# A change to a kernel

A Trainium2 kernel in raw Bass. Each change is traced through the code before it is run; then its result is given, and at the end why.

## The inputs

From the reference program:

~~~python
D_MODEL = 1024
BATCH = 1
SEQ = 256
DEPTH = 2
DEC_BATCH = 1
DEC_SEQ = 64
PAST_LEN = 128
CHUNK = 64
Q_BLOCK = 128
HEAD_DIM = 64
MIX_WIDTH = D_MODEL
H_MEM = 4
MEM_WIDTH = H_MEM * HEAD_DIM
SELF_WIDTH = MIX_WIDTH - MEM_WIDTH
H_A = SELF_WIDTH // (2 * HEAD_DIM)
H_B = SELF_WIDTH // HEAD_DIM
N_MEM = 256
N_BUCKETS = 32
REL_MAX_DIST = 128
D_FF = ((8 * D_MODEL // 3 + 127) // 128) * 128
N_A = DEPTH // 2
N_B = DEPTH - N_A
EPS = 1e-6
NEG_INF = -1e30
SCALE = HEAD_DIM ** -0.5
kernel_name = 'yoco_diff_fox_streaming_step'
~~~

The reference program's inputs, by name, type and shape:

~~~text
x_prompt: float32 [1, 256, 1024]
x_sample: float32 [1, 64, 1024]
mem_prompt: float32 [1, 256, 1024]
cache_a_k: float32 [1, 1, 128, 6, 2, 64]
cache_a_v: float32 [1, 1, 128, 6, 128]
cache_b_k: float32 [1, 128, 12, 64]
cache_b_v: float32 [1, 128, 12, 64]
cache_b_logf: float32 [1, 128, 12]
cache_mem_k: float32 [2, 1, 256, 4, 64]
cache_mem_v: float32 [2, 1, 256, 4, 64]
rel_table: float32 [32, 6]
g_ffn1: float32 [2, 1024]
w_ffn1_in: float32 [2, 1024, 5632]
w_ffn1_out: float32 [2, 2816, 1024]
g_attn: float32 [2, 1024]
g_ffn2: float32 [2, 1024]
w_ffn2_in: float32 [2, 1024, 5632]
w_ffn2_out: float32 [2, 2816, 1024]
w_out: float32 [2, 1024, 1024]
g_mem: float32 [2, 1024]
w_mkv: float32 [2, 1024, 512]
g_qm: float32 [2, 64]
g_km: float32 [2, 64]
w_in_a: float32 [1, 1024, 2560]
g_qa: float32 [1, 64]
g_ka: float32 [1, 64]
lam_q1: float32 [1, 64]
lam_k1: float32 [1, 64]
lam_q2: float32 [1, 64]
lam_k2: float32 [1, 64]
g_sub: float32 [1, 128]
w_in_b: float32 [1, 1024, 1024]
g_qb: float32 [1, 64]
g_kv: float32 [1024]
w_kv: float32 [1024, 1548]
b_f: float32 [12]
g_kb: float32 [64]
~~~

## The kernel

This version passes the check below. Parts that the changes do not touch are left out, as marked.

~~~python
import math
from contextlib import ExitStack
import concourse.bass as bass
import numpy as np
from concourse import mybir
F32 = mybir.dt.float32
F32R = mybir.dt.float32r
ALU = mybir.AluOpType
ACT = mybir.ActivationFunctionType
AX = mybir.AxisListType
P = 128
D = 1024
# ... lines 13 to 15 left out
ROWS_P, ROWS_S, PAST, N_MEM = 256, 64, 128, 256
R = ROWS_P + ROWS_S
HD = 64
H_A, H_B, H_MEM = 6, 12, 4
N_BUCKETS = 32
# ... lines 21 to 24 left out
BLK = KD * 256
# ... lines 26 to 45 left out
NORM = {"in0": 0, "mkv0": 1, "pa": 2, "in1": 3, "kv": 4, "pb": 5, "in3": 6}
HNORM = {"mkv0": (0, 2, 0), "mkv1": (1, 2, 2), "pa_k": (2, 6, 4), "pa_q": (3, 6, 10), "pa_m": (4, 2, 16),
         "sub": (5, 6, 18), "kv": (6, 6, 24), "pb_m": (7, 2, 30), "pb_q": (8, 6, 32)}
# ... lines 49 to 62 stand in the diff
    at, table = 0, {}
    for name, n in sizes:
        table[name] = (at, n)
        at += n
    return table, at
# ... lines 68 to 79 left out
        heads.append(dict(kind="fox", tile=t, q=[t] * 5, segs=CHUNKED,
                          turn=[(0, 0, 0), (128, 0, 128), (256, 0, 256), (384, 1, 0),
                                (512, 0, 384), (640, 1, 128), (768, 1, 256), (896, 1, 384)],
                          turned=(512, 512)))
    memory.append(dict(kind="mem_s", tile=6, q=[6, 7], segs=[(4, 0, 0, 0, 256), (4, 1, 0, 512, 256)],
                       turn=[(0, 0, 0), (128, 1, 0), (512, 0, 128), (640, 1, 128)], turned=(256, 256)))
    for t in (6, 7):
        memory.append(dict(kind="mem", tile=t, q=[t] * 4,
                           segs=[(c, c // 2, 256 * (c % 2), 256 * c, 256) for c in range(4)],
                           turn=[(0, 0, 0), (128, 1, 0), (256, 0, 128), (384, 1, 128),
                                 (512, 0, 256), (640, 1, 256), (768, 0, 384), (896, 1, 384)],
                           turned=(512, 512)))
# ... lines 92 to 99 left out
EW = 1024
DEC = 832
DEC_HI = 640
def encoder_kernel(nc, a):
    ctx = ExitStack()
    with ctx:
        def sb(name, shape, dt=F32, where=ctx):
            return where.enter_context(nc.sbuf_tensor(name, shape, dt))
        def sem(name):
            return ctx.enter_context(nc.semaphore(name))
# ... lines 110 to 123 left out
        with ExitStack() as region:
            sb("below", [P, 14 * R], F32, region)
            dec = sb("dec", [P, DEC], F32R, region)
        qk = sb("qk", [P, 14, R])
        vT = sb("vT", [P, 6, R])
        mixhi = sb("mixhi", [P, KD, R], F32R)
        mixlo = sb("mixlo", [P, KD, R], F32R)
        with ExitStack() as region:
            sb("beneath", [P, 8 * R], F32, region)
            memt = sb("memt", [P, KD, N_MEM], F32, region)
        with ExitStack() as region:
            sb("under", [P, 4 * 640], F32, region)
        qz = sb("qz", [P, 8, 5, P])
        rt0, rt1, rt2 = sb("rt0", [P, R]), sb("rt1", [P, R]), sb("rt2", [P, R])
        with ExitStack() as region:
            turns = sb("turns", [P, DEC + DEC_HI], F32R, region)
        with ExitStack() as region:
            gate = sb("gate", [P, 2, R], F32, region)
# ... lines 142 to 146 left out
            sq = sb("sq", [P, 2, R], F32, region)
            wf = sb("wf", [P, WF], F32, region)
        pt = sb("pt", [P, 2, EW])
# ... lines 150 to 155 stand in the diff
        hsq_lo = sb("hsq_lo", [P, 2, R], F32R)
        with ExitStack() as region:
            memhi = sb("memhi", [P, KD, N_MEM], F32R, region)
            memlo = sb("memlo", [P, KD, N_MEM], F32R, region)
        with ExitStack() as region:
            bias8 = sb("bias8", [P, H_A, 256], F32, region)
        kbT = sb("kbT", [P, 6, R])
# ... lines 163 to 169 left out
        kmT = sb("kmT", [P, 2, 2, N_MEM])
# ... lines 171 to 189 left out
        rc = sb("rc", [P, 2, 5])
        lf = sb("lf", [P, 3, H_B])
        lf8 = sb("lf8", [P, 4, H_B])
# ... lines 193 to 198 stand in the diff
        OB = ctx.enter_context(nc.psum_tensor("outs", [P, 1024], F32))
        MS, HS = OB[:, 0:512], OB[:, 512:1024]
        def part(array, offsets, name):
# ... lines 202 to 206 left out
        def out_tile_of(t):
            return qk[:, t if t < 6 else t + 6, :]
        def tile_a(j):
# ... lines 210 to 215 stand in the diff
        hi_ready = [sem(f"hi_ready{s}") for s in range(2)]
        lo_ready = [sem(f"lo_ready{s}") for s in range(2)]
        half_used = sem("half_used")
        acc_ready = sem("acc_ready")
        acc_free = sem("acc_free")
# ... lines 221 to 231 left out
        hr_ready = sem("hr_ready")
        aux_ready = sem("aux_ready")
        aux_free = sem("aux_free")
# ... lines 235 to 292 left out
        d_cache_a = sem("d_cache_a")
        d_cache_b = sem("d_cache_b")
# ... lines 295 to 300 stand in the diff
        weights = {"mkv0": a["w_mkv"][0:2], "mkv1": a["w_mkv"][2:4], "pa": a["w_in_a"], "pb": a["w_in_b"],
                   "kv": a["w_kv"], "wo0": a["w_out"][0:4], "wo1": a["w_out"][4:8],
                   "in0": a["w_ffn1_in"][0:22], "in1": a["w_ffn2_in"][0:22],
                   "in2": a["w_ffn1_in"][22:44], "in3": a["w_ffn2_in"][22:44],
                   "out0": a["w_ffn1_out"][0:16], "out1": a["w_ffn2_out"][0:16],
# ... lines 306 to 308 left out
        def _(sp):
            def load_pair(stage, i, n):
                size = block_size(stage)
                for s in range(2):
                    if not isinstance(n, int) or n >= 1:
                        sp.wait_ge(lo_ready[s], n)
# ... lines 315 to 317 left out
            def load_stage(stage, first=0, end=None):
                end = end or dict((q[0], q[1]) for q in STAGES)[stage]
                if end - first > 1:
                    with sp.Fori(first, end) as i:
                        load_pair(stage, i, PAIR0[stage] + i)
                else:
                    load_pair(stage, first, PAIR0[stage] + first)
            stores = [0]
            def store(dst, src):
                sp.dma_start(dst, src).then_inc(d_out, 16)
                stores[0] += 1
            x_v = a["xT"]
            for q, (k0, k1) in enumerate(START):
                own = slice(256 * k0, 256 * k1)
                sp.dma_start(x[:, k0:k1], x_v[:, k0:k1]).then_inc(d_x[q], 16)
# ... lines 333 to 337 left out
            sp.wait_ge(piece_lo, 3)
            sp.dma_start(raw[0][:, 0:BLK // 2], weights["in0"][2][:, 0:BLK // 2]).then_inc(d_third, 16)
            sp.wait_ge(lo_ready[0], 1)
            sp.dma_start(raw[0][:, BLK // 2:BLK], weights["in0"][2][:, BLK // 2:BLK]).then_inc(landed[0], 16)
            sp.wait_ge(lo_ready[1], 1)
            sp.dma_start(raw[1][:], weights["in0"][3]).then_inc(landed[1], 16)
            sp.dma_start(memt[:], a["memT"]).then_inc(d_mem, 16)
# ... lines 345 to 365 stand in the diff
            store(a["o_avT"].rearrange("(k p) r -> p k r", p=P), vT[:])
            load_stage("in1")
            sp.wait_ge(av_done, NU)
            sp.dma_start(ckT[:], a["cbkT"].rearrange("(k p) r -> p k r", p=P)).then_inc(d_cache_b, 16)
            sp.dma_start(cv[:], a["cbv"]).then_inc(d_cache_b, 16)
            sp.dma_start(cmk[:], a["cmkT"][1].rearrange("(k p) r -> p k r", p=P)).then_inc(d_cache_b, 16)
            sp.dma_start(cmv[:], a["cmv"][1].rearrange("(k p) r -> p k r", p=P)).then_inc(d_cache_b, 16)
            sp.dma_start(wf[:], a["wf"]).then_inc(d_cache_b, 16)
            load_stage("out1")
            load_stage("kv")
            load_stage("in2", 0, 1)
# ... lines 377 to 383 stand in the diff
            store(a["o_lf"][128:256], lf[:, 1])
            store(a["o_lf"][256:320], lf[64:128, 2])
            load_stage("out2")
            load_stage("pb")
# ... lines 388 to 391 left out
            for q, end in ((0, 2), (2, 4), (4, 6), (6, 7), (7, 8)):
                sp.wait_ge(acc_free, TILE0["out3"] + end)
                store(y_v[:, q:end], x[:, q:end])
            sp.wait_ge(d_out, 16 * stores[0])
        @block.tensor
        def _(pe):
# ... lines 398 to 417 left out
            def head_stat(hn, j, w):
                idx, s_n, s0 = HNORM[hn]
                if j == 0 and hn in IN_MS:
                    pe.wait_ge(r_ready, NORM[hn[0:2]] + 1)
                if j == 0 and HEAD_FREE[hn] >= 1:
                    pe.wait_ge(hr_ready, HEAD_FREE[hn])
# ... lines 424 to 430 left out
            def wait_aux(f):
                if f >= 2:
                    pe.wait_ge(aux_free, f - 1)
            def head_broadcast(hn, f0, w, tiles=None):
                idx, s_n, _ = HNORM[hn]
                pe.wait_ge(hr_ready, idx + 1)
                for n, j in enumerate(range(s_n) if tiles is None else tiles):
                    wait_aux(f0 + n)
                    mm(aux[(f0 + n) % 2][:, 0:w], pair_of(j), rs[:, 0:w], start=True, stop=True
                       ).then_inc(aux_ready, 1)
# ... lines 441 to 452 left out
            def projection(stage, w, groups, tiles, xin=(xhi, xlo), norm_at=0, after=None, before=None, within=None):
                n0, t0, x0 = PAIR0[stage], TILE0[stage], XN0[stage]
                for j in range(tiles):
                    if before:
                        before(j)
                    pair, slot, col = j // 4, (j // 2) % 2, j % 2
                    halves = stage == "mkv1" and j == 0
                    if halves:
                        pe.wait_ge(mkv_half, 1)
                    elif col == 0:
                        pe.wait_ge(lo_ready[slot], n0 + pair + 1)
                    wait_acc(t0 + j)
                    each = None
                    if j == 0:
                        def each(k):
                            pe.wait_ge(xn_lo, x0 + k + 1)
                            if halves and k == KD // 2:
                                pe.wait_ge(lo_ready[slot], n0 + pair + 1)
                    if within and j == tiles - 1:
                        each = within
                    if stage == "kv" and j == tiles - 1:
                        for first in (True, False):
                            last = product(banks[(t0 + j) % 4][:, 0:w], slot, col, 256, range(KD), KD,
                                           lambda k: xin[0][:, k, 0:w], lambda k: xin[1][:, k, 0:w], first, not first,
                                           part=range(4) if first else range(4, KD))
                            last.then_inc(kv_half if first else acc_ready, 1)
                    else:
                        product(banks[(t0 + j) % 4][:, 0:w], slot, col, 256, range(KD), KD,
                                lambda k: xin[0][:, k, 0:w], lambda k: xin[1][:, k, 0:w], True, True, each
                                ).then_inc(acc_ready, 1)
                    if j == norm_at and stage in NORM:
                        row_norm(stage, w)
                    for hn, first, lag in groups:
                        if 0 <= j - lag - first < HNORM[hn][1]:
                            head_stat(hn, j - lag - first, w)
                    if after:
                        after(j)
# ... lines 490 to 553 left out
            def ffn_out(stage, after=None):
                n0, t0 = PAIR0[stage], TILE0[stage]
                h0 = {"out0": 0, "out1": KF, "out2": 2 * KF, "out3": 3 * KF}[stage]
                def body(i, first):
                    for q in range(2):
                        for slot in range(2):
                            pe.wait_ge(lo_ready[slot], n0 + 2 * i + q + 1)
                            if slot == 0:
                                wait_acc(t0 + 2 * i + q, 2)
                            each = None
                            if first and q == 0:
                                def each(k, slot=slot):
                                    pe.wait_ge(hl_ready, h0 + slot * (KF // 2) + k + 1)
                            last = product(banks[q][:, 0:R], slot, 0, P,
                                           range(slot * (KF // 2), KF), KF // 2,
                                           lambda k: hhi[:, k, :], lambda k: hlo[:, k, :],
                                           slot == 0, slot == 1, each)
                            last.then_inc(acc_ready if slot else half_used, 1)
                        if after:
                            after(2 * i + q)
                body(0, True)
                if after:
                    for i in range(1, 4):
                        body(i, False)
                else:
                    with pe.Fori(1, 4) as i:
                        body(i, False)
            def attention(layer):
# ... lines 582 to 627 left out
                def turns_of(i):
                    unit, u = units[i], u0 + i
                    diff = unit["kind"] == "diff"
                    for n, (at, b, to) in enumerate(unit["turn"]):
                        half = len(unit["turn"]) // 2
# ... lines 633 to 655 left out
                def values(i):
# ... lines 657 to 672 left out
                    elif unit["kind"] == "mem":
                        for c in range(2):
                            for h in range(2):
                                at = (t - 6) * P + h * HD
                                last = mm(OB[two[h], 0:256], vm[:, layer, c, at:at + HD], weights_of(512 * c, 4, h),
                                          start=c == 0, stop=c == 1)
                    elif unit["kind"] == "fox":
                        for v, out, lo, n, start, stop in ((vrow[:, 0], 0, 0, 4, True, False), (vrow[:, 1], 2, 4, 2, False, True),
                                                           (cv, 4, 6, 1, True, False), (vrow[:, 2], 4, 7, 1, False, True)):
                            for h in range(2):
                                at = t * P + h * HD
# ... lines 684 to 845 left out
            def left_mkv(d):
# ... lines 847 to 849 left out
                st = f"mkv{layer}"
                if d == 0:
                    head_stat("mkv1", 0, N_MEM)
                    head_stat("mkv1", 1, N_MEM)
# ... lines 854 to 861 stand in the diff
            projection("mkv1", N_MEM, [], 4, after=stats_mkv0)
            ffn_out("out0", left_mkv)
            aux_by = [[AUX0["pa_q4"] + 1] + [AUX0["pa_q4"] + 2] * 2 + [AUX0["pa_m"] + 1] + [AUX0["kv"]] * 5,
# ... lines 865 to 867 left out
            def before_pa(j):
                if j == 19:
                    pe.wait_ge(acc_free, TILE0["pa"] + 18)
                    pe.wait_ge(aux_free, AUX0["pa_q"] + 1)
# ... lines 872 to 875 left out
            def within_pa(k):
                if k == 4:
                    turn_slot(AUX0["pa_v"] + 2, vT, [(v, 2 * P, 64, v * P) for v in range(4)])
# ... lines 879 to 886 stand in the diff
                    turn_slot(AUX0["pa_v"] + 4, vT, [(4 + v, 2 * P, 64, v * P) for v in range(2)])
                    head_broadcast("pa_q", AUX0["pa_q4"], R, [4])
            projection("pa", R, [("pa_k", 0, 2), ("pa_q", 6, 2)], 20, after=after_pa, before=before_pa,
# ... lines 890 to 894 left out
            def forget_gates(j):
                if j != 11:
                    return
                wait_aux(AUX0["kv"])
# ... lines 899 to 904 left out
                last.then_inc(aux_ready, 1)
            projection("kv", R, [("kv", 0, 2)], 12, before=forget_gates)
            def tail_kv(i, j):
                f = AUX0["kv"] + 1
                if i == 1 and j < 3:
                    if j == 0:
                        pe.wait_ge(acc_free, TILE0["kv"] + 12)
# ... lines 912 to 914 left out
                if i == 1 and j == 3:
                    f += 6
                    wait_aux(f)
                    for c, lo in enumerate((0, 128, 192)):
# ... lines 919 to 926 stand in the diff
                if j != 1:
                    return
                f = AUX0["dec"]
                pe.wait_ge(lf_ready, 1)
                pe.wait_ge(d_turns, 16)
                def add(out, chunk, at, w, first, last):
# ... lines 933 to 938 left out
                add(aux[f % 2][:, 192:384], 1, DEC, 192, False, True).then_inc(aux_ready, 1)
# ... lines 940 to 944 left out
                add(aux[f % 2][:, 256:448], 2, DEC + 448, 192, False, True).then_inc(aux_ready, 1)
            def before_pb(j):
                if j == 7:
                    pe.wait_ge(acc_free, TILE0["pb"] + 6)
                    pe.wait_ge(aux_free, AUX0["pb_m"] + 2)
# ... lines 950 to 961 left out
        def _(act):
# ... lines 963 to 966 left out
            def split_hi(slot, n, size, used_sem, used):
                act.wait_ge(landed[slot], 16 * n + 16)
                if used_sem is not None:
# ... lines 970 to 972 left out
            def split_half(stage, q):
                slot, half = q // 2, slice(q % 2 * BLK // 2, (q % 2 + 1) * BLK // 2)
# ... lines 975 to 979 left out
            def inverse_root(src, np_, w, out_sem, n, tmp=(rt0, rt1, rt2)):
# ... lines 981 to 983 left out
                nc.scalar.activation(t2_, src, ACT.Ln, bias=epsc[0:np_, :]).then_inc(root, 1)
# ... lines 985 to 996 left out
            def head_root(hn, w, **tmp):
                idx, s_n, s0 = HNORM[hn]
# ... lines 999 to 1004 stand in the diff
                    act.wait_ge(hstat, s - 1)
                nc.scalar.activation(hsq_hi[:, s % 2, 0:w], src, ACT.Square).then_inc(hsq_ready, 1)
            def input_hi(src, dst, gname, k):
                nc.scalar.activation(dst, src, ACT.Identity,
                                     scale=gain[:, GAIN[gname] + k:GAIN[gname] + k + 1]).then_inc(xn_hi, 1)
            def stream_square(g, k, src, w):
                if g or k >= 2:
                    act.wait_ge(ssum_step, KD * g + k - 1)
                nc.scalar.activation(sq[:, k % 2, 0:w], src, ACT.Square).then_inc(sq_ready, 1)
            def projection(stage, w, groups, tiles, dst, roots_at, late_split=False, early_split=False,
                           after=None, before=None):
                n0, t0 = PAIR0[stage], TILE0[stage]
                nxt = block_size(NEXT[stage])
                if early_split:
                    split_hi(0, n0 + 1, nxt, acc_ready, t0 + 2)
                if stage in NORM:
                    row_norm(stage, w)
                for j in range(tiles):
                    if before:
                        before(j)
                    pair, slot, col = j // 4, (j // 2) % 2, j % 2
                    if col == 1 and not (late_split and j >= tiles - 3) and not (early_split and j == 1) and not (
                            stage == "kv" and j == tiles - 1):
                        size = BLK if pair < tiles // 4 - 1 else nxt
                        split_hi(slot, n0 + pair + 1, size, acc_ready, t0 + j + 1)
                    for hn, first in groups:
                        if 0 <= j - first < HNORM[hn][1]:
                            act.wait_ge(acc_free, t0 + j + 1)
                            head_square(hn, j - first, dst(j), w)
                    if j in roots_at:
                        head_root(roots_at[j], w)
                    if after:
                        after(j)
# ... lines 1038 to 1063 left out
            def ffn_out(stage, gname, xn, after=None):
                n0, t0 = PAIR0[stage], TILE0[stage]
                def body(i, size):
                    for q in range(2):
                        d = 2 * i + q
                        nsz = size if (size is not None and q == 1) else BLK_OUT
                        if nsz:
                            split_hi(0, n0 + d + 1, nsz, half_used, hu0[stage] + d + 1)
                        last = isinstance(i, int) and d == 7
                        if nsz and not last:
                            split_hi(1, n0 + d + 1, nsz, acc_ready, t0 + d + 1)
                        if xn:
                            act.wait_ge(ssum_step, KD * NORM[xn] + d - 1)
                            act.wait_ge(acc_free, t0 + d + 1)
                            settle()
                            nc.scalar.activation(xhi[:, bass.ds(d, 1), :], x[:, bass.ds(d, 1), :],
                                                 ACT.Identity, scale=gain[:, bass.ds(GAIN[gname] + d, 1)]
                                                 ).then_inc(xn_hi, 1)
                            nc.scalar.activation(sq[:, q, :], x[:, bass.ds(d, 1), :].rearrange("p o r -> p (o r)"),
                                                 ACT.Square).then_inc(sq_ready, 1)
                        if nsz and last:
                            split_hi(1, n0 + d + 1, nsz, acc_ready, t0 + d + 1)
                if after:
                    for i in range(3):
                        body(i, None)
                        after(2 * i + 1)
                else:
                    with act.Fori(0, 3) as i:
                        body(i, None)
                body(3, block_size(NEXT[stage]) if stage in NEXT else 0)
# ... lines 1094 to 1104 left out
            def attention(layer):
# ... lines 1106 to 1144 left out
                def out_copy(i):
                    unit, u = units[i], u0 + i
                    act.wait_ge(av_done, u + 1)
                    if unit["kind"] == "mem_s":
                        dst, o = qk[:, 12:14, ROWS_P:R], OB[:, 0:P].rearrange("p (c r) -> p c r", c=2)
                    else:
                        w = R if unit["kind"] == "fox" else ROWS_P
                        dst, o = out_tile_of(unit["tile"])[:, 0:w], OB[:, 0:w]
# ... lines 1153 to 1254 left out
            act.wait_ge(acc_ready, TILE0["mkv0"])
            for k in range(KD):
                input_hi(memt[:, k, :], xhi[:, k, 0:N_MEM], "mem1", k)
# ... lines 1258 to 1267 stand in the diff
                exps_a()
                f = AUX0["pa_v"] + 2
                act.wait_ge(aux_free, f)
# ... lines 1271 to 1277 stand in the diff
            ffn_in("in1")
            ffn_out("out1", "kv", "kv")
# ... lines 1280 to 1286 stand in the diff
                    act.wait_ge(acc_ready, TILE0["kv"] + 12)
                input_hi(x[:, k, :], xhi[:, k, :], "ffn1_1", k)
            split_hi(1, PAIR0["in2"], BLK, acc_ready, TILE0["in2"])
# ... lines 1290 to 1299 left out
            def decays_hi(j):
# ... lines 1301 to 1303 left out
                for q, (lo, w) in enumerate(((0, 384), (384, 448))):
                    f = AUX0["dec"] + q
                    act.wait_ge(aux_ready, f + 1)
                    nc.scalar.activation(dec[0:H_B, lo:lo + w], aux[f % 2][0:H_B, 0:w], ACT.Copy
                                         ).then_inc(dec_hi, 1)
            projection("pb", R, [("pb_m", 0), ("pb_q", 2)], 8, tile_b, {3: "pb_m"}, True,
                       after=decays_hi, before=lambda j: exps_b() if j == 7 else None)
# ... lines 1311 to 1315 left out
        def _(dve):
            tt, stt, ts = nc.vector.tensor_tensor, nc.vector.scalar_tensor_tensor, nc.vector.tensor_scalar
# ... lines 1318 to 1328 left out
            def split_half(stage, q):
                slot, half = q // 2, slice(q % 2 * BLK // 2, (q % 2 + 1) * BLK // 2)
# ... lines 1331 to 1345 left out
            def row_norm(stage, w):
                v, half = newton(MS[:, 0:w], P, w, (rt0, rt1, rt2))
                stt(out=r[:, 0:w], in0=v, scalar=-3.0, in1=half, op0=ALU.add, op1=ALU.mult).then_inc(r_ready, 1)
                dve.wait_ge(r_ready, NORM[stage] + 1)
            def head_root(hn, w, tmp=(rt0, rt1, rt2)):
# ... lines 1351 to 1364 stand in the diff
                    last = stt(out=qz[half, t, :, HD * e:HD * e + HD],
                               in0=src[half, :].rearrange("p (c r) -> p c r", c=5), scalar=g[half, :],
                               in1=scale[half, 0:R].rearrange("p (c r) -> p c r", c=5), op0=ALU.mult, op1=ALU.mult)
                last.then_inc(used, 1)
            def take_slot(f, dst, n, at, w):
                dve.wait_ge(aux_ready, f + 1)
                nc.vector.tensor_copy(dst, aux[f % 2][0:n, at:at + w]).then_inc(aux_free, 1)
# ... lines 1372 to 1382 left out
            def query_tile(f, src, t, name):
                dve.wait_ge(aux_ready, f + 1)
                query_blocks(src, t, hgain(name), aux[f % 2])
            def input_lo(src, at, k, w, lo=xlo, hi=xhi):
                stt(out=lo[:, k, 0:w], in0=src, scalar=gain[:, at:at + 1], in1=f32(hi[:, k, 0:w]),
                    op0=ALU.mult, op1=ALU.subtract).then_inc(xn_lo, 1)
# ... lines 1389 to 1392 left out
            def projection(stage, w, tiles, dst, roots_at, late_split=False, after=None, early_split=False,
                           before=None):
                n0, t0 = PAIR0[stage], TILE0[stage]
                nxt = block_size(NEXT[stage])
                if early_split:
                    dve.wait_ge(hi_ready[0], n0 + 2)
                    tt(wlo[0][:, 0:nxt // 2], raw[0][:, 0:nxt // 2], f32(whi[0][:, 0:nxt // 2]), ALU.subtract
                       ).then_inc(mkv_half, 1)
                if stage in NORM:
                    row_norm(stage, w)
                for j in range(tiles):
                    pair, slot, col = j // 4, (j // 2) % 2, j % 2
                    if before:
                        before(j)
                    dve.wait_ge(acc_ready, t0 + j + 1)
                    tt(dst(j), banks[(t0 + j) % 4][:, 0:w], r[:, 0:w],
                       ALU.mult).then_inc(acc_free, 1)
                    if early_split and j == 0:
                        tt(wlo[0][:, nxt // 2:nxt], raw[0][:, nxt // 2:nxt], f32(whi[0][:, nxt // 2:nxt]), ALU.subtract
                           ).then_inc(lo_ready[0], 1)
                    if after:
                        after(j)
                    if col == 1 and not (late_split and j >= tiles - 3) and not (early_split and j == 1) and not (
                            stage == "kv" and j == tiles - 1):
                        split_lo(slot, n0 + pair + 1, BLK if pair < tiles // 4 - 1 else nxt)
                    if j in roots_at:
                        head_root(roots_at[j], w)
# ... lines 1420 to 1455 left out
            def ffn_out(stage, gname, xn, after=None):
                n0, t0 = PAIR0[stage], TILE0[stage]
                def body(i, size):
                    for q in range(2):
                        d = 2 * i + q
                        nsz = BLK_OUT if (size is None or q == 0) else size
                        if nsz:
                            split_lo(0, n0 + d + 1, nsz)
                        dve.wait_ge(acc_ready, t0 + d + 1)
                        xd = x[:, bass.ds(d, 1), :]
                        stt(out=xd, in0=banks[q][:, 0:R].unsqueeze(1), scalar=0.5, in1=xd,
                            op0=ALU.mult, op1=ALU.add).then_inc(acc_free, 1)
                        last = isinstance(i, int) and d == 7
                        if nsz and not last:
                            split_lo(1, n0 + d + 1, nsz)
                        if xn:
                            dve.wait_ge(xn_hi, XN0[xn] + d + 1)
                            stt(out=xlo[:, bass.ds(d, 1), :], in0=xd, scalar=gain[:, bass.ds(GAIN[gname] + d, 1)],
                                in1=f32(xhi[:, bass.ds(d, 1), :]), op0=ALU.mult, op1=ALU.subtract
                                ).then_inc(xn_lo, 1)
                        if nsz and last:
                            split_lo(1, n0 + d + 1, nsz)
                        if after:
                            after(d)
                if after:
                    for i in range(3):
                        body(i, None)
                else:
                    with dve.Fori(0, 3) as i:
                        body(i, None)
                body(3, block_size(NEXT[stage]) if stage in NEXT else 0)
# ... lines 1487 to 1499 left out
            def attention(layer):
                units, u0 = UNITS[layer], NU * layer
                def maxima(i, bank):
# ... lines 1503 to 1508 left out
                    for n, (c, b, at, to, keys) in enumerate(unit["segs"]):
# ... lines 1510 to 1512 left out
                        if unit["kind"] == "diff":
                            add = bias8[:, unit["tile"], low:low + keys]
                        elif unit["kind"] == "fox":
                            add = causal[:, low:low + keys]
                        else:
                            add = zero[:, 0:1].broadcast_to([P, keys])
# ... lines 1519 to 1522 left out
                def invert(i, bank, scaled=False):
# ... lines 1524 to 1534 left out
                    for n in own:
                        _, _, _, at, keys = unit["segs"][n]
# ... lines 1537 to 1550 left out
                def copy_second(i):
# ... lines 1552 to 1555 left out
                    if unit["kind"] == "diff":
                        dst, src = pt[:, u % 2, 256:512], aux[1][:, 0:256]
                    else:
                        w = unit["turned"][1]
                        dst, src = pt[:, u % 2, 512:512 + w], aux[1][:, 0:w]
                    nc.vector.tensor_copy(dst, src).then_inc(pt_second, 1)
                def out_tile(i):
# ... lines 1563 to 1565 left out
                    if unit["kind"] == "mem_s":
                        dst, o = qk[:, 12:14, ROWS_P:R], OB[:, 0:P].rearrange("p (c r) -> p c r", c=2)
                    else:
                        w = R if unit["kind"] in ("fox", "diff") else ROWS_P
                        dst, o = out_tile_of(t)[:, 0:w], OB[:, 0:w]
# ... lines 1571 to 1688 left out
            def hgain(name):
                return gain[:, HGAIN[name]:HGAIN[name] + 1]
            def memory_in(i):
                if i == 0:
                    inputs_lo("mkv0", "mem0", lambda k: memt[:, k, :], N_MEM, memlo, memhi)
                if i == 1:
                    dve.wait_ge(trel_ready, 1)
                    ts(trel[:], HS[0:H_A, 0:NREL + 1], 1.0 / SCALE, None, ALU.mult).then_inc(bias_in, 1)
                if i == 2:
                    dve.wait_ge(d_const, CONST)
                    tt(lamt[:, 0, :], lamv[:, 0, :], lamv[:, 1, :], ALU.mult)
                    link(tt(lamt[:, 1, :], lamv[:, 2, :], lamv[:, 3, :], ALU.mult))
                    nc.vector.tensor_reduce(lam[:, 0:2], lamt[:], AX.X, ALU.add).then_inc(lam_sum, 1)
            ffn_in("in0", lambda i: memory_in(i - 1) if i else None)
            inputs_lo("mkv1", "mem1", lambda k: memt[:, k, :], N_MEM)
# ... lines 1704 to 1709 stand in the diff
                st = f"mkv{layer}"
                if d == 0:
# ... lines 1712 to 1719 stand in the diff
                    nc.vector.memset(vrow[64:128, 2, :], 0.0)
                    dve.wait_ge(lam_exp, 1)
                    link(tt(lam[:, 0:1], lam[:, 3:4], lam[:, 2:3], ALU.subtract))
# ... lines 1723 to 1728 left out
            ffn_out("out0", "attn_0", "pa", left_mkv)
            link(tt(idd[:], ident[:, 0:HD], ident[:, HD:P], ALU.add))
            link(ts(idd[:], idd[:], lam[:, 1:2], None, ALU.mult))
# ... lines 1732 to 1740 stand in the diff
                        query_tile(AUX0["pa_q"] + q, qk[:, q, :], q, "qa")
                if j == 18:
                    maxima_a()
                    for c in range(2):
                        take_slot(AUX0["pa_v"] + c, vrow[:, c, 0:512], P, 0, 512)
            def before_last(j):
# ... lines 1747 to 1750 left out
                dve.wait_ge(aux_free, f + 3)
                dve.wait_ge(aux_ready, f + 4)
                nc.vector.tensor_copy(vrow[:, 0:2, 512:768], aux[(f + 3) % 2][:, 0:512].rearrange("p (c v) -> p c v", c=2)
                                      ).then_inc(aux_free, 1)
            projection("pa", R, 20, tile_a, {8: "pa_k", 14: "pa_q"}, True, after_pa, before=before_last)
# ... lines 1756 to 1764 left out
            projection("kv", R, 12, lambda j: kbT[:, j, :] if j < 6 else vT[:, j - 6, :], {7: "kv"},
                       before=lambda j: inputs_lo("in2", "ffn1_1", lambda k: x[:, k, :], R, tiles=range(4)) if j == 11 else None)
# ... lines 1767 to 1769 left out
            dve.wait_ge(aux_ready, AUX0["kv"] + 1)
            link(nc.vector.tensor_copy(zT, gates[32:32 + H_B, 0:R]))
            link(tt(zT, gates[0:H_B, 0:R], zT, ALU.add))
            tt(zT, zT, r[0:H_B, :], ALU.mult).then_inc(aux_free, 1)
            def tail_kv(i, j):
# ... lines 1775 to 1780 left out
                if i == 1 and j == 3:
                    f += 6
                    dve.wait_ge(aux_ready, f + 1)
                    for c in range(3):
                        last = tt(lz[:, c, :], aux[f % 2][:, 16 * c:16 * c + H_B], bfb[:], ALU.add)
                    last.then_inc(aux_free, 1)
                    dve.wait_ge(aux_free, f + 1)
                    stt(out=lt[:, 0], in0=lz[:], scalar=-1.0, in1=lz[:], op0=ALU.mult, op1=ALU.max).then_inc(lf_step, 1)
                if i == 2 and j == 0:
# ... lines 1790 to 1796 stand in the diff
                    link(nc.vector.reciprocal(rec, rec))
                    link(ts(poly, u, 1 / 5, -1 / 4, ALU.mult, ALU.add))
                    for c in (1 / 3, -1 / 2, 1.0):
                        link(tt(poly, poly, u, ALU.mult))
# ... lines 1801 to 1816 left out
            def decays_lo(j):
                if j != 3:
                    return
                for q, (lo, w) in enumerate(((0, 384), (384, 448))):
                    f = AUX0["dec"] + q
                    dve.wait_ge(dec_hi, q + 1)
                    tt(dec[32:32 + H_B, lo:lo + w], aux[f % 2][0:H_B, 0:w], f32(dec[0:H_B, lo:lo + w]), ALU.subtract
                       ).then_inc(aux_free, 1)
            def after_pb(j):
                decays_lo(j)
                if j == 5:
                    for q in range(2):
                        dve.wait_ge(aux_ready, AUX0["pb_m"] + q + 1)
# ... lines 1830 to 1832 left out
            projection("pb", R, 8, tile_b, {3: "pb_m"}, True, after_pb,
                       before=lambda j: inverse_b() if j == 7 else None)
# ... lines 1835 to 1981 left out
def _t5_bucket(rel):
    half = N_BUCKETS // 2
# ... lines 1984 to 2032 left out
    for at in (0, 32):
# ... lines 2034 to 2036 left out
        gate = [_blocks(a[n + "_in"][q][:, 0:D_FF], 256) for q in range(2)]
# ... lines 2038 to 2084 left out
~~~

## The check

Each version is built for the chip and then run in the instruction-level simulator with its race detector on. The run must end, and the outputs must be finite and agree with the reference within bounds. A version can fail by a data race, a semaphore race, a deadlock, NaN or inf, wrong values, a read of memory that it has not written, or a refusal by the build. The simulator fills memory that was never written with NaN and refuses most reads of bytes that still belong to an earlier tile.

## Change 1, to the kernel above

~~~diff
--- before.py
+++ after.py
@@ -49,14 +49,15 @@
 IN_MS = ("pa_q", "pb_m")
 HEAD_FREE = {"mkv0": 0, "mkv1": 1, "pa_k": 2, "pa_q": 2, "pa_m": 3, "sub": 5, "kv": 6, "pb_m": 7, "pb_q": 7}
 AUX0 = {"mkv0": 0}
-AUX0["mkv1"] = AUX0["mkv0"] + 2 + 2
-AUX0["pa_k"] = AUX0["mkv1"] + 2 + 2
-AUX0["pa_q"] = AUX0["pa_k"] + 6
+AUX0["mkv1"] = AUX0["mkv0"] + 2
+AUX0["pa_q"] = AUX0["mkv1"] + 2
 AUX0["pa_v"] = AUX0["pa_q"] + 4
 AUX0["pa_q4"] = AUX0["pa_v"] + 5
 AUX0["pa_m"] = AUX0["pa_q4"] + 2
 AUX0["kv"] = AUX0["pa_m"] + 2
-AUX0["dec"] = AUX0["kv"] + 1 + 6 + 1 + 6
+AUX0["dec"] = AUX0["kv"] + 1 + 6 + 1
+ROWS = {"mkv0": (0, 2, N_MEM), "mkv1": (1, 2, N_MEM), "pa_k": (2, 6, R), "kv": (3, 6, R)}
+SCALED = {"mkv0": 0, "mkv1": 2, "pa_k": 4, "kv": 10}
 AUX0["pb_m"] = AUX0["dec"] + 2
 WF = KD * HD + HD
 def offsets(sizes):
@@ -150,6 +151,7 @@
         ew0 = sb("ew0", [P, EW])
         dg = sb("dg", [P, 2, 5, HD])
         idd = sb("idd", [P, HD])
+        spread_rows = pt[:].rearrange("p a b -> p (a b)")
         hsq = sb("hsq", [P, R])
         ew = [ew0[:], ew12[:, 0], ew12[:, 1]]
         hsq_hi = sb("hsq_hi", [P, 2, R], F32R)
@@ -193,6 +195,7 @@
         lf8_hi = sb("lf8_hi", [P, 3 * H_B + P], F32R)
         lf8_lo = sb("lf8_lo", [P, 3 * H_B + P], F32R)
         zT = qk[0:H_B, 13, :]
+        rows_out = nc.dram_tensor("rows_out", [4, 12, R], F32, kind="Internal").ap()
         scratch = nc.dram_tensor("bias_scratch", [64, H_A, NREL + 1], F32, kind="Internal").ap()
         banks = [ctx.enter_context(nc.psum_tensor(f"bank{i}", [P, 512], F32)) for i in range(6)]
         aux = [banks[4], banks[5]]
@@ -210,6 +213,10 @@
             return qk[:, 6 + j, :] if j < 6 else qk[:, j - 6, :] if j < 12 else vT[:, j - 12, :] if j < 18 else qk[:, j - 6, :]
         def tile_b(j):
             return qk[:, 6 + j, :] if j < 2 else qk[:, j - 2, :]
+        def row_tile(hn, j):
+            n, tiles, w = ROWS[hn]
+            at = 512 * n if n < 2 else 0
+            return spread_rows[:, at + j * w:at + (j + 1) * w]
         def pair_of(column):
             return spread[:, column * P:(column + 1) * P]
         landed = [sem(f"landed{s}") for s in range(2)]
@@ -295,6 +302,9 @@
         d_scratch = sem("d_scratch")
         d_bias = sem("d_bias")
         d_out = sem("d_out")
+        d_rows_out = sem("d_rows_out")
+        d_rows = sem("d_rows")
+        k_scaled = sem("k_scaled")
         const_loads = [(select, a["select"]), (late, a["late"]), (hot, a["hot"]), (table, a["table"]),
                        (lamv, a["lamv"])]
         CONST = 16 * len(const_loads)
@@ -345,21 +355,24 @@
             load_stage("in0", 2)
             load_stage("mkv0")
             load_stage("mkv1")
-            load_stage("out0", 0, 4)
-            for layer in range(2):
+            load_stage("out0", 0, 5)
+            def store_memory(layer):
                 st = f"mkv{layer}"
-                sp.wait_ge(aux_free, AUX0[st] + 4)
+                sp.wait_ge(k_scaled, SCALED[st] + 2)
+                sp.wait_ge(aux_free, AUX0[st] + 2)
                 store(a["o_mkT"][layer].rearrange("(k p) r -> p k r", p=P), kmT[:, layer])
                 store(a["o_mv"][layer].rearrange("(k p) r -> p k r", p=P), vm[:, layer])
-                if layer == 0:
-                    load_stage("out0", 4, 6)
+            store_memory(0)
+            load_stage("out0", 5, 6)
             sp.dma_start(ckT[:], a["cakT"].rearrange("(k p) r -> p k r", p=P)).then_inc(d_cache_a, 16)
             sp.dma_start(cv[:], a["cav"]).then_inc(d_cache_a, 16)
             load_stage("out0", 6, 7)
             sp.dma_start(cmk[:], a["cmkT"][0].rearrange("(k p) r -> p k r", p=P)).then_inc(d_cache_a, 16)
             sp.dma_start(cmv[:], a["cmv"][0].rearrange("(k p) r -> p k r", p=P)).then_inc(d_cache_a, 16)
             load_stage("out0", 7)
-            load_stage("pa")
+            load_stage("pa", 0, 1)
+            store_memory(1)
+            load_stage("pa", 1)
             load_stage("wo0")
             sp.wait_ge(aux_free, AUX0["kv"])
             store(a["o_akT"].rearrange("(k p) r -> p k r", p=P), qk[:, 6:12])
@@ -377,7 +390,7 @@
             sp.wait_ge(acc_free, TILE0["kv"] + 12)
             store(a["o_bvT"].rearrange("(k p) r -> p k r", p=P), vT[:])
             load_stage("in2", 1)
-            sp.wait_ge(aux_free, AUX0["dec"])
+            sp.wait_ge(k_scaled, SCALED["kv"] + 6)
             store(a["o_bkT"].rearrange("(k p) r -> p k r", p=P), kbT[:])
             sp.wait_ge(lf_ready, 1)
             store(a["o_lf"][0:128], lf[:, 0])
@@ -854,8 +867,6 @@
                 if d % 2 == 0:
                     pe.wait_ge(acc_free, TILE0[st] + 4)
                     turn_values(AUX0[st], vmT[:, 2 * layer:2 * layer + 2], 2, [(0, P), (P, P)])
-                else:
-                    head_broadcast(st, AUX0[st] + 2, N_MEM)
             ffn_in("in0", stats=biases)
             pe.wait_ge(bias_in, 1)
             projection("mkv0", N_MEM, [], 4, xin=(memhi, memlo))
@@ -879,8 +890,6 @@
                 if k == 6:
                     turn_slot(AUX0["pa_v"] + 3, vT, [(4 + v, c * P, P, (2 * c + v) * P) for c in range(2) for v in range(2)])
             def after_pa(j):
-                if 11 <= j < 14:
-                    head_broadcast("pa_k", AUX0["pa_k"] + 2 * j - 22, R, [2 * j - 22, 2 * j - 21])
                 if 16 <= j < 18:
                     head_broadcast("pa_q", AUX0["pa_q"] + 2 * j - 32, R, [2 * j - 32, 2 * j - 31])
                 if j == 19:
@@ -919,8 +928,6 @@
                         last = nc.tensor.transpose(aux[f % 2][:, 16 * c:16 * c + H_B], zT[:, lo:lo + P],
                                                    ident[0:H_B, 0:H_B])
                     last.then_inc(aux_ready, 1)
-                if i == 2 and j < 3:
-                    head_broadcast("kv", f + 7 + 2 * j, R, [2 * j, 2 * j + 1])
             ffn_in("in2", tail_kv)
             ffn_out("out2")
             def decays(j):
@@ -999,6 +1006,17 @@
                 act.wait_ge(hstat, s0 + s_n)
                 src = MS if hn in IN_MS else HS
                 inverse_root(src[0:64, 0:w], 64, w, hr_ready, idx + 1, **tmp)
+            def rows_to_memory(hn):
+                n, tiles, w = ROWS[hn]
+                act.wait_ge(hr_ready, HNORM[hn][0] + 1)
+                act.dma_start(rows_out[n, 0:2 * tiles, 0:w], rt0[0:2 * tiles, 0:w]).then_inc(d_rows_out, 16)
+            def rows_from_memory(hn):
+                n, tiles, w = ROWS[hn]
+                act.wait_ge(d_rows_out, 16 * (n + 1))
+                for e in range(2):
+                    src = bass.AP(rows_out.tensor, (12 * n + e) * R, [[0, HD], [2 * R, tiles], [1, w]])
+                    dst = spread_rows[HD * e:HD * e + HD, 512 * n if n < 2 else 0:(512 * n if n < 2 else 0) + tiles * w]
+                    act.dma_start(dst.rearrange("p (t r) -> p t r", t=tiles), src).then_inc(d_rows, 16)
             def head_square(hn, j, src, w):
                 s = HNORM[hn][2] + j
                 if s >= 2:
@@ -1258,10 +1276,26 @@
             projection("mkv0", N_MEM, [("mkv0", 0)], 4, lambda j: kmT[:, 0, j, :], {}, early_split=True)
             act.wait_ge(lam_sum, 1)
             nc.scalar.activation(lam[:, 2:4], lam[:, 0:2], ACT.Exp).then_inc(lam_exp, 1)
-            projection("mkv1", N_MEM, [("mkv1", 0)], 4, lambda j: kmT[:, 1, j, :], {1: "mkv0"})
-            ffn_out("out0", "attn_0", "pa", lambda d: head_root("mkv1", N_MEM) if d == 1 else None)
+            projection("mkv1", N_MEM, [("mkv1", 0)], 4, lambda j: kmT[:, 1, j, :], {1: "mkv0"},
+                       after=lambda j: rows_to_memory("mkv0") if j == 3 else None)
+            def memory_rows(d):
+                if d == 1:
+                    rows_from_memory("mkv0")
+                    head_root("mkv1", N_MEM)
+                if d == 3:
+                    rows_to_memory("mkv1")
+                if d == 5:
+                    rows_from_memory("mkv1")
+            ffn_out("out0", "attn_0", "pa", memory_rows)
             exps_a, attention_a = attention(0)
             exps_b, attention_b = attention(1)
+            def key_rows(hn):
+                def after(j):
+                    if j == 9:
+                        rows_to_memory(hn)
+                    if j == 10:
+                        rows_from_memory(hn)
+                return after
             def before_last(j):
                 if j != 19:
                     return
@@ -1271,7 +1305,7 @@
                 act.wait_ge(aux_ready, f + 1)
                 nc.scalar.activation(vrow[0:64, 2, 0:512], aux[f % 2][0:64, 0:512], ACT.Copy).then_inc(aux_free, 1)
             projection("pa", R, [("pa_k", 0), ("pa_q", 6), ("pa_m", 18)], 20, tile_a, {7: "pa_k", 13: "pa_q"}, True,
-                       before=before_last)
+                       before=before_last, after=key_rows("pa_k"))
             attention_a()
             mix_out("wo0", 0, "ffn2_0", "in1")
             act.wait_ge(d_out, STORED["in1"])
@@ -1280,7 +1314,7 @@
             act.wait_ge(d_cache_b, 80)
             act.wait_ge(acc_ready, TILE0["kv"])
             nc.scalar.activation(wfs[:], wf[:], ACT.Copy).then_inc(wf_hi_ready, 1)
-            projection("kv", R, [("kv", 0)], 12, lambda j: kbT[:, j, :], {7: "kv"})
+            projection("kv", R, [("kv", 0)], 12, lambda j: kbT[:, j, :], {7: "kv"}, after=key_rows("kv"))
             act.wait_ge(kv_half, 1)
             for k in range(KD):
                 if k == 4:
@@ -1351,14 +1385,17 @@
                 src = MS if hn in IN_MS else HS
                 v, half = newton(src[0:64, 0:w], 64, w, tmp)
                 val = tmp[0]
+                if hn in ROWS:
+                    stt(out=val[0:64, 0:w], in0=v, scalar=-3.0, in1=half, op0=ALU.add, op1=ALU.mult).then_inc(hr_ready, 1)
+                    return
                 stt(out=val[0:64, 0:w], in0=v, scalar=-3.0, in1=half, op0=ALU.add, op1=ALU.mult)
                 link(stt(out=rs[0:64, 0:w], in0=v, scalar=-3.0, in1=half, op0=ALU.add, op1=ALU.mult))
                 tt(rs[32:64, 0:w], val[32:64, 0:w], f32(rs[32:64, 0:w]), ALU.subtract).then_inc(hr_ready, 1)
-            def head_scale(hn, f0, dst, g, w, tiles=None):
-                for n, j in enumerate(range(HNORM[hn][1]) if tiles is None else tiles):
-                    dve.wait_ge(aux_ready, f0 + n + 1)
-                    stt(out=dst(j), in0=dst(j), scalar=g(j), in1=aux[(f0 + n) % 2][:, 0:w],
-                        op0=ALU.mult, op1=ALU.mult).then_inc(aux_free, 1)
+            def head_scale(hn, dst, g, tiles):
+                dve.wait_ge(d_rows, 32 * (ROWS[hn][0] + 1))
+                for j in tiles:
+                    stt(out=dst(j), in0=dst(j), scalar=g(j), in1=row_tile(hn, j), op0=ALU.mult, op1=ALU.mult
+                        ).then_inc(k_scaled, 1)
             def query_blocks(src, t, g, scale, used=aux_free):
                 for e in range(2):
                     half = slice(HD * e, HD * e + HD)
@@ -1704,6 +1741,9 @@
             projection("mkv0", N_MEM, 4, lambda j: kmT[:, 0, j, :] if j < 2 else vmT[:, j - 2, :], {}, early_split=True)
             projection("mkv1", N_MEM, 4, lambda j: kmT[:, 1, j, :] if j < 2 else vmT[:, j, :], {1: "mkv0"})
             def left_mkv(d):
+                if d in (3, 7):
+                    layer = d // 4
+                    head_scale(f"mkv{layer}", lambda j: kmT[:, layer, j, :], lambda j: hgain(f"km{layer}"), range(2))
                 if d > 3:
                     return
                 layer = d // 2
@@ -1712,8 +1752,6 @@
                     dve.wait_ge(d_scratch, 128)
                 if d % 2 == 0:
                     take_values(AUX0[st], 2, [(0, P), (P, P)], lambda c: vm[:, layer, c, :])
-                else:
-                    head_scale(st, AUX0[st] + 2, lambda j: kmT[:, layer, j, :], lambda j: hgain(f"km{layer}"), N_MEM)
                 if d == 1:
                     head_root("mkv1", N_MEM)
                 if d == 2:
@@ -1732,9 +1770,8 @@
             maxima_a, inverse_a, attention_a = attention(0)
             maxima_b, inverse_b, attention_b = attention(1)
             def after_pa(j):
-                if 11 <= j < 14:
-                    head_scale("pa_k", AUX0["pa_k"] + 2 * j - 22, lambda k: qk[:, 6 + k, :], lambda k: hgain("ka"), R,
-                               [2 * j - 22, 2 * j - 21])
+                if 13 <= j < 16:
+                    head_scale("pa_k", lambda k: qk[:, 6 + k, :], lambda k: hgain("ka"), [2 * j - 26, 2 * j - 25])
                 if 16 <= j < 18:
                     dve.wait_ge(zeroed, 1)
                     for q in (2 * j - 32, 2 * j - 31):
@@ -1790,7 +1827,7 @@
                     dve.wait_ge(lf_act, 1)
                     ts(lt[:, 2], lt[:, 1], 1.0, None, ALU.add).then_inc(lf_step, 1)
                 if i == 2 and j < 3:
-                    head_scale("kv", f + 7 + 2 * j, lambda k: kbT[:, k, :], lambda k: hgain("kb"), R, [2 * j, 2 * j + 1])
+                    head_scale("kv", lambda k: kbT[:, k, :], lambda k: hgain("kb"), [2 * j, 2 * j + 1])
                 if i == 2 and j == 1:
                     dve.wait_ge(lf_step, 2)
                     link(ts(rec, lt[:, 2], 1.0, 2.0 ** -23, ALU.subtract, ALU.max))
~~~

### Trace

1. Hunks in order.
- Aux slots: mkv0 and mkv1 lose 2 each, pa_k loses 6, kv loses 6. `ROWS` and `SCALED` are new.
- `spread_rows` is a flat view of `pt`, 2048 fp32 words per partition.
- `rows_out` is a DRAM tensor [4, 12, 320]; `row_tile` indexes `spread_rows`; semaphores `d_rows_out`, `d_rows`, `k_scaled` are new.
- SP: `store_memory` waits on `k_scaled` and `aux_free`; out0 and pa loads are reordered around it.
- PE: the broadcasts for mkv, pa_k and kv go.
- ACT: `rows_to_memory` stores `rt0` to DRAM; `rows_from_memory` loads it back, broadcast, into `pt`. Calls are placed in mkv1, out0, pa and kv.
- DVE: `head_root` ends early for `ROWS`; `head_scale` reads SBUF and increments `k_scaled`. Calls move to d = 3 and 7 and j = 13 to 15; kv's stay at in2 i = 2.

2. Slot arithmetic: do counts and uses agree? AUX0 becomes mkv0 0, mkv1 2, pa_q 4, pa_v 8, pa_q4 13, pa_m 15, kv 17, dec 25. Each mkv keeps two value slots. kv keeps 1 + 6 + 1 = 8 slots, and the last, f + 6 = 24, is the transposes' slot. For pa, removing six slots starts pa_q at 4. The counts agree.

3. `k_scaled`: mkv0 gives 2, mkv1 4, pa_k 10, kv 16. The waits are 2, 4 and 16. Only DVE increments it, in program order. The store of `o_akT` waits `aux_free` 17, whose DVE increments include pa_q tiles taken at j = 16 and 17, after the scaling at 13 to 15. These match.

4. Can a `d_rows` wait be met by the wrong DMA? DVE waits 32 at d = 3, while mkv1's pair is issued by ACT at d = 5. ACT's d = 5 body holds `act.wait_ge(acc_free, t0 + d + 1)`, and DVE gives that increment only after its own d = 3 wait. For pa_k, ACT passed `acc_free` waits of pa, which follow DVE's d = 7 wait. The kv pair comes later still. `d_rows_out` is waited before each next store. No mixing is found.

5. Is `rt0` overwritten under the store? For mkv0, ACT stores at mkv1 j = 3 and waits `d_rows_out` 16 at d = 1, before `head_root("mkv1", ...)`. mkv1: stored after d = 3, waited after d = 5, with the pa row norm later. pa_k: stored at j = 9, waited at j = 10, pa_q's root at 13. kv: stored at 9, waited at 10. The printed uses of `rt0` stay behind those waits.

6. Does a wait close a cycle? At pa j = 9 ACT waits `hr_ready` 3, which DVE gives in tile 8; PE needs for tile 8 the slot 0 weights ACT split at j = 5. For kv the wait is 7, given at DVE j = 7, needing tile 7, split earlier. `HEAD_FREE` waits are on the same increments. ACT's out0 `after` is called at 1, 3 and 5, which covers all three calls. DVE's d = 3 needs the loads of ACT's d = 1. No cycle. `store_memory(1)` now follows the first pa load and needs `k_scaled` 4, from out0 d = 7, which needs no pa weights.

7. Shapes and operands. mkv0 uses columns 0 to 511, mkv1 512 to 1023, pa_k and kv 0 to 1919: inside 2048. The DRAM source starts at (12n + e)·320 with steps 0, 640 and 1, so tile t reads row 2t + e, at most 11. The destination takes partitions from dim 0 only, 64 each. The `stt` has SBUF operands starting at partition 0, so both inputs share a quadrant. That head h sits in row h rests on `select`, which is left out.

8. Who else owns the bytes of `pt`? Just before it the code has `with ExitStack() as region:` with `gate = sb("gate", [P, 2, R], F32, region)`, then omitted lines 142 to 146, then `sq = sb("sq", [P, 2, R], F32, region)` and `wf = sb("wf", [P, WF], F32, region)`, all released before `pt = sb("pt", [P, 2, EW])`. Space released by a region is what the next `sb` receives, so `pt` starts where the last region starts. Before this change `pt` held data only in attention, when `gate`, `sq` and `wf` are idle. Now it is filled in out0 and kept into in2, when they are not.

9. Case one: `sq` and `wf` share the region opened for `gate`. Then `gate` is `pt` words 0 to 639, exactly kv row tiles 0 and 1. ACT issues kv's loads at kv j = 10. DVE reads them only at in2 i = 2, in `tail_kv`. ffn_in computes its gates in between, in i = 0 and 1. Its body is left out, but `gate` has two 320-wide slots that in2 cycles through. ACT nowhere in print waits `d_rows`, so nothing printed orders a gate write against the DMA write, nor the DVE read against later gate writes. If the omitted lines add little, `sq` lies from 640 and also meets mkv1's words 512 to 1023.

10. Case two: lines 142 to 146 close that region and open another with `sq` first. Then `sq` is words 0 to 639 and mkv0's rows 0 to 511 land on it. In out0 with `xn` = "pa", ACT runs `nc.scalar.activation(sq[:, q, :], ...)` for every d. After d = 1 it issues the loads, then at d = 2 writes `sq[:, 0]`, words 0 to 319, having waited `ssum_step` and `acc_free`, neither tied to `d_rows`. The DMA's write and ACT's write are unordered; so is the DMA's write against GpSimd's reading of the d = 1 square. The Trainium skill's DMA page says only the completion semaphore shows that data has landed.

11. Is there an escape? Padding ahead of `sq` in lines 142 to 146, as `beneath` does for `memt`, could move `sq` off `pt`, but not `gate`. That cannot be read here. pa_k alone is clean either way: no squares or gates run between pa j = 10 and j = 15.

12. Weighing. Counts, semaphores, `rt0` and DRAM rows hold. The new long life of data in `pt` meets a write of `sq` or `gate` in both plain layouts, with no semaphore between the ACT-queue load and ACT's own write. The detector should report that before values are compared; wrong key scales would follow otherwise. The forecast is a data race, with the unseen five lines as the main doubt.

Verdict before the run: it fails with a data race (chance of passing: 30 in 100).

### Result

The version failed with a data race.

~~~text
RaceCondition: Single-core race (core 0)
WRITE(gate) without proper synchronization with prior op WRITE(pt) that updates d_rows to 112, but this WRITE only waited on d_rows >= 96. The prior op is SDMA packets on HWDGE queue of Activation (qActDynamicHW) engines 0,1,2,3,4,5,6,7,8,9,10,11,12,13,14,15 (#12 on engine 0).
Prior Instruction I-7366 : ACT DMACopy wait:S[d_rows_out]>=64 out=[dt.float32@pt_set:[[2048, 64], [320, 6], [1, 320]]] in=[dt.float32@rows_out_set+11520:[[0, 64], [640, 6], [1, 320]]] queue=qActDynamicHW mode=Copy oob_is_err=True cce_op=AluOpType.bypass single_packet=False ant_dge_precooked=False  update:S[d_rows]+=16
Current Instruction I-9015 : DVE TensorTensor wait:S[acc_ready]>=153 out=[dt.float32@gate_set:[[640, 128], [1, 320]]] in=[dt.float32@bank0_set:[[512, 128], [1, 320]], dt.float32@r_set:[[320, 128], [1, 320]]] op=AluOpType.mult  update:S[acc_free]++1
~~~

## Trying a fix

Step 9 found this: the kv load I-7366 raises `d_rows` to 112, while DVE's `gate` write I-9015 has waited only 96. The set-off line is `head_scale("kv"` at in2 i = 2. A repair must finish all six scalings before in2's first gate; waiting alone would leave overwritten rows.

~~~diff
--- before.py
+++ after.py
@@ -1800,5 +1800,9 @@
             tt(rests, wf[:, 0:KD * HD].rearrange("p (k c) -> p k c", c=HD)[:, :, low], f32(rests), ALU.subtract
                ).then_inc(wf_lo_ready, 1)
-            projection("kv", R, 12, lambda j: kbT[:, j, :] if j < 6 else vT[:, j - 6, :], {7: "kv"},
+            def after_kv(j):
+                if j == 11:
+                    head_scale("kv", lambda k: kbT[:, k, :], lambda k: hgain("kb"), range(6))
+                    dve.wait_ge(k_scaled, SCALED["kv"] + 6)
+            projection("kv", R, 12, lambda j: kbT[:, j, :] if j < 6 else vT[:, j - 6, :], {7: "kv"}, after=after_kv,
                        before=lambda j: inputs_lo("in2", "ffn1_1", lambda k: x[:, k, :], R, tiles=range(4)) if j == 11 else None)
             gates = aux[AUX0["kv"] % 2]
@@ -1827,6 +1831,4 @@
                     dve.wait_ge(lf_act, 1)
                     ts(lt[:, 2], lt[:, 1], 1.0, None, ALU.add).then_inc(lf_step, 1)
-                if i == 2 and j < 3:
-                    head_scale("kv", lambda k: kbT[:, k, :], lambda k: hgain("kb"), [2 * j, 2 * j + 1])
                 if i == 2 and j == 1:
                     dve.wait_ge(lf_step, 2)
~~~

DVE now waits `d_rows` 128 after kv tile 11, scales six tiles and waits `k_scaled` 16 before any in2 gate. ACT issues the loads at j = 10, needing nothing from DVE's tile 11, so no cycle should form. Counts stay 16. The remaining risk is another unseen tenant of `pt` or an order in the omitted lines, which the first race could have hidden; it weighs moderately. Chance of passing: 82 in 100.

The patched version passed the check.

The run confirms that finishing kv scaling before in2's gates removes the race; it did not test the `k_scaled` wait alone, nor run on a chip. The patch cures the fault and gives up scaling interleaved with in2. "A repair must finish all six scalings" is too narrow: rows held off `gate` and the other buffers of its region would also do. "The set-off line" names the wrong line: scaling stood at i = 2 before the change too. What set the race off is the new load into `spread_rows`, issued by `key_rows("kv")`.

## Why change 1 failed

Two things decide the case. An engine may rely on the bytes of a DMA, or write over them, only after the full completion count, as the Trainium skill's DMA page says. The bytes must also stay untouched until their last read.

Before the change the kv scales came through `aux` slots in PSUM under `aux_ready`, so no gate could touch them. On a chip (not run) the values could be spoiled in two ways: the load lands over a gate, or a gate replaces rows that key scaling reads later.

The trace in hindsight. Step 9 decided it: kv rows loaded at j = 10, read at i = 2, with gates written between.

Step 12, "no semaphore between the ACT-queue load and ACT's own write", is false for the reported pair: the writer is `DVE TensorTensor`. Step 9 likewise looked for a wait on ACT; its finding of an unordered gate write holds, but the wait that was missing is DVE's.

Step 6, "which needs no pa weights", is false. In out0's last body DVE runs `split_lo(0, n0 + d + 1, nsz)` and `split_lo(1, n0 + d + 1, nsz)` on pa's first weight pair before it calls `after(d)` at d = 7. So `k_scaled` 4 needs that pair. No cycle forms, because SP issues `load_stage("pa", 0, 1)` ahead of `store_memory(1)`.

Step 8, "filled in out0 and kept into in2", is false: separate fills are made, and only the kv fill, issued at kv j = 10, reaches in2.

Steps 8 to 10 rested on left-out layout lines. The result settles that `gate` overlaps `pt`. Step 10's second fault, `sq` against mkv0's rows, went unreported, and the patched version passes with those rows in `pt`, so that layout likely does not hold. The same goes for the end of step 9, `sq` against mkv1's words 512 to 1023: those rows stay in `pt` too.

To carry over. When a DMA load is given a buffer whose space was released by an earlier region, list every tensor of that region that shares bytes with the load. Check that the earlier uses of those bytes are ordered before the load, and that no engine or other DMA writes them between the load's issue and the last read of the loaded bytes; a wait on the load's full count alone would still let such a write replace them.
